# A change to a kernel

A Trainium2 kernel in Tile. Each change is traced through the code before it is run; then its result is given, and at the end why.

## The inputs

From the reference program:

~~~python
D_MODEL = 1024
BATCH = 1
SEQ = 1024
DEPTH = 2
GDN_HEADS = 4
GDN_DK = 128
GDN_DV = 128
CONV_WIDTH = 4
GDN_CHUNK = 64
ATT_HEADS = 4
ATT_DH = 128
IDX_HEADS = 4
IDX_DH = 64
TOPK_MAX = 256
Q_BLOCK = 128
GLA_HEADS = 4
GLA_DK = D_MODEL // 2 // GLA_HEADS
GLA_DV = D_MODEL // GLA_HEADS
GLA_RANK = 16
GLA_TAU = 16.0
GLA_CHUNK = 64
N_GROUPS = 4
EXPERTS_PER_GROUP = 8
N_EXPERTS = N_GROUPS * EXPERTS_PER_GROUP
TOP_K_EXPERTS = 2
D_EXPERT = 512
MOE_BLOCK = 128
ROPE_THETA = 10000.0
EPS = 1e-6
GDN_QK = GDN_HEADS * GDN_DK
GDN_V = GDN_HEADS * GDN_DV
ATT_W = ATT_HEADS * ATT_DH
EVEN_SPLITS = [GDN_QK, GDN_QK, GDN_V, GDN_V, GDN_HEADS, GDN_HEADS,
               ATT_W, ATT_W, ATT_W, IDX_HEADS * IDX_DH, IDX_DH, IDX_HEADS]
EVEN_IN = int(sum(EVEN_SPLITS))
EVEN_MIX = GDN_V + ATT_W
ODD_SPLITS = [GLA_HEADS * GLA_DK, GLA_HEADS * GLA_DK, GLA_HEADS * GLA_DV,
              GLA_HEADS * GLA_DV, GLA_RANK]
ODD_IN = int(sum(ODD_SPLITS))
ODD_MIX = GLA_HEADS * GLA_DV
~~~

The reference program's inputs, by name, type and shape:

~~~text
x: float32 [1, 1024, 1024]
c: float32 [1, 1024]
positions: int32 [1, 1024]
ada_w: float32 [2, 1024, 6144]
ada_b: float32 [2, 6144]
norm_mix: float32 [2, 1024]
norm_ffn: float32 [2, 1024]
even_w_in: float32 [1, 1024, 3916]
gdn_conv_w: float32 [1, 4, 1536]
gdn_a_log: float32 [1, 4]
gdn_dt_bias: float32 [1, 4]
gdn_out_norm: float32 [1, 128]
even_w_out: float32 [1, 1024, 1024]
gla_w_in: float32 [1, 1024, 3088]
gla_w_gate2: float32 [1, 16, 512]
gla_b_gate2: float32 [1, 512]
gla_out_norm: float32 [1, 256]
gla_w_out: float32 [1, 1024, 1024]
router_group_w: float32 [2, 1024, 4]
router_group_b: float32 [2, 4]
router_exp_w: float32 [2, 4, 1024, 8]
router_exp_b: float32 [2, 4, 8]
exp_w1: float32 [2, 32, 1024, 512]
exp_w3: float32 [2, 32, 1024, 512]
exp_w2: float32 [2, 32, 512, 1024]
final_norm: float32 [1024]
~~~

## The kernel

This version passes the check below. Parts that the changes do not touch are left out, as marked.

~~~python
import math
import itertools
from contextlib import ExitStack, nullcontext
import numpy as np
import concourse.bass as bass
import concourse.tile as tile
from concourse import mybir
F32 = mybir.dt.float32
F32R = mybir.dt.float32r
BF = mybir.dt.bfloat16
I32 = mybir.dt.int32
I16 = mybir.dt.int16
U8 = mybir.dt.uint8
AF = mybir.ActivationFunctionType
OP = mybir.AluOpType
# ... lines 16 to 18 left out
P = 128
T = 1024
NT = T // P
D = 1024
KD = D // P
# ... lines 24 to 27 left out
F4 = [P, 4, P]
def bcast(ap, n):
    return bass.AP(tensor=ap.tensor, offset=ap.offset, ap=[[0, n]] + [list(x) for x in ap.ap])
def merge(gens):
    gens = list(gens)
    while gens:
        gens = [g for g in gens if next(g, g) is not g]
        yield
def chain(gens):
    for g in gens:
        yield from g
def take_turns(gens, n=2):
    wait = list(gens)
    gens = [wait.pop(0) for _ in range(min(n, len(wait)))]
    while gens:
        g = gens.pop(0)
        if next(g, g) is not g:
            gens.append(g)
            yield
        elif wait:
            gens.insert(0, wait.pop(0))
def roll(gens, n):
    wait = list(gens)
    gens = []
    while wait or gens:
        gens += [wait.pop(0) for _ in range(min(n - len(gens), len(wait)))]
        gens = [g for g in gens if next(g, g) is not g]
        yield
def run(gen):
    for _ in gen:
        pass
def as4(p):
    return p.rearrange("p (h t) -> p h t", h=4)
def col4(x):
    return x[:, :, None].to_broadcast(F4)
class Trunk:
    def __init__(self, tc, ctx, d, out):
        self.tc, self.nc, self.ctx, self.d, self.out = tc, tc.nc, ctx, d, out
        self.cp = ctx.enter_context(tc.tile_pool(name="const", bufs=1))
        self.dram = ctx.enter_context(tc.tile_pool(name="scratch", bufs=1, space=DRAM))
        v = tc.nc.vector
        self.tt, self.ts, self.stt, self.red = v.tensor_tensor, v.tensor_scalar, v.scalar_tensor_tensor, v.tensor_reduce
        self.act, self.mm, self.tr = tc.nc.scalar.activation, tc.nc.tensor.matmul, tc.nc.tensor.transpose
    def pool(self, st, name, bufs=1, **kw):
        return st.enter_context(self.tc.tile_pool(name=name, bufs=bufs, reuse_waits="tile", **kw))
    def psum(self, st, name):
        return self.pool(st, name, space=PSUM)
    def state(self):
        self.hbuf = self.dram.tile([T, D], F32, name="hbuf")
        self.ybuf = self.dram.tile([2 * T, D], F32, name="ybuf")
        self.x2 = self.dram.tile([T, D], F32, name="x2")
        self.obuf = self.dram.tile([T, D], F32, name="obuf")
# ... lines 80 to 90 left out
        self.ts(t.bitcast(I32), y.bitcast(I32), 1, None, op0=OP.logical_shift_right)
# ... lines 92 to 108 left out
        nc, cp, ts, tt = self.nc, self.cp, self.ts, self.tt
# ... lines 110 to 169 left out
        nc, ts, stt = self.nc, self.ts, self.stt
# ... lines 171 to 199 left out
    def cond_setup(self):
# ... lines 201 to 207 left out
        self.mods = self.dram.tile([2, 6 * D], F32, name="mods")
    def ada_steps(self, rounds, wp, pp, load, wait):
        nc, cp = self.nc, self.cp
        n, total = 0, 2 * KD * len(rounds)
        w = load(0)
        for layer, g in rounds:
# ... lines 214 to 218 left out
            for k in range(KD):
                for u in range(2):
                    n += 1
                    ahead = load(n) if n < total else None
# ... lines 223 to 226 left out
                    w = ahead
# ... lines 228 to 231 left out
            for _ in range(wait):
# ... lines 233 to 244 left out
    def ada_tile(self, i, rounds):
        (layer, g), (k, u) = rounds[i // (2 * KD)], divmod(i % (2 * KD), 2)
# ... lines 247 to 251 left out
    def mod_row(self, layer, v):
        return bcast(self.mods[layer, v * D:(v + 1) * D], P)
    def normalise(self, sp, xs, junk, outs=None):
# ... lines 255 to 257 left out
        for j, x in enumerate(xs):
            self.act(junk, x, AF.Square, accum_out=ss[:, j:j + 1])
        self.rsqrt(sp, rs, ss, 1.0 / D, EPS, "nr")
        for j, x in enumerate(xs):
# ... lines 262 to 267 left out
    def mixer_norm(self, layer, get, sp, pp, tag, hh, hl):
        act, a, sh = self.act, self.acol[layer], self.mod_col(layer, 0)
        for i0 in range(0, NT, 2):
            for n, y in enumerate(get(i0)):
# ... lines 272 to 284 left out
                sl = slice(i * P, (i + 1) * P)
                act(hh[:, :, sl], hf, AF.Copy)
                self.tt(hl[:, :, sl], hf, hh[:, :, sl].bitcast(F32), op=OP.subtract)
            yield
    def load_group(self, wp, w, c0, cols, width, take=None):
# ... lines 290 to 292 left out
        for h in range(4):
            ks = slice(2 * h, 2 * h + 2)
# ... lines 295 to 299 left out
    def tok_proj(self, pp, hT, w, i, cols):
        (hh, hl), (hi, lo) = hT, w
        ps = pp.tile([P, 512], F32, name="pj", bufs=3)
        sl = slice(i * P, (i + 1) * P)
        for k in range(KD):
            self.mm3(ps[:, :cols], (hh[:, k, sl], hl[:, k, sl]), (hi[:, k, :cols], lo[:, k, :cols]), k == 0, k == KD - 1)
        return ps
    def chan_proj(self, pp, hT, w, c, u):
        (hh, hl), (hi, lo) = hT, w
        ps = pp.tile([P, 512], F32, name="pj", bufs=3)
        sl, cc = slice(u * 512, (u + 1) * 512), slice(c * P, (c + 1) * P)
        for k in range(KD):
            self.mm3(ps, (hi[:, k, cc], lo[:, k, cc]), (hh[:, k, sl], hl[:, k, sl]), k == 0, k == KD - 1)
# ... lines 313 to 338 left out
    def even_inproj(self):
        nc, tc, d = self.nc, self.tc, self.d
        tt, ts, stt, act = self.tt, self.ts, self.stt, self.act
# ... lines 342 to 345 left out
        self.qbT = self.dram.tile([4, P, T], F32, name="qbT")
        self.kbT = self.dram.tile([4, P, T], F32, name="kbT")
        W = 324
# ... lines 349 to 357 left out
        xs = [xp.tile([P, D], F32, name=f"x{i}") for i in range(NT)]
# ... lines 359 to 362 left out
        junk = xp.tile([P, D], BF, name="junk")
# ... lines 364 to 370 left out
        run(self.ada_steps([(0, 0)], ap_, pp, first, 0))
# ... lines 372 to 380 left out
        next(norm)
        self.rope_tables(hp)
        rounds = [(0, 1), (0, 2), (1, 0), (1, 1), (1, 2)]
        def later(i):
            x = ap_.tile([P, 1024], F32, name="adaw", bufs=2)
            with tc.issue_after(copied[0].ins):
                nc.gpsimd.dma_start(x, self.ada_tile(i, rounds))
            return x
        ada = self.ada_steps(rounds, ap_, pp, later, 2)
# ... lines 390 to 393 left out
        def rope(mk, x, o, i, H, E, step):
            cs = self.cos[:, i, None, None, ::step].to_broadcast([P, H, 2, E])
            sn = self.sin[:, i, None, None, ::step].to_broadcast([P, H, 2, E])
# ... lines 397 to 403 left out
        for i in range(NT):
            if i % 2 == 0:
                next(norm, None)
# ... lines 407 to 409 left out
            copied.append(nc.gpsimd.tensor_copy(r[:, 5], r[:, 4]))
# ... lines 411 to 416 left out
            if i >= 2:
                next(ada, None)
# ... lines 419 to 425 left out
        def score(i):
# ... lines 427 to 429 left out
            for u in range(n):
                c = slice(u * S // n, (u + 1) * S // n)
# ... lines 432 to 447 left out
        def conv():
            ahead = self.load_group(wp, w, 0, 256, W)
            for g in range(6):
                wg = ahead
                if g < 5:
                    ahead = self.load_group(wp, w, (g + 1) * 256, 256, W)
                for c in range(2):
# ... lines 455 to 457 left out
                    for u in range(2):
                        ps = self.chan_proj(pj, hT, wg, c, u)
                        act(xc[:, 4 + u * 512:4 + (u + 1) * 512], ps, AF.Copy)
                        next(ada, None)
# ... lines 462 to 470 left out
        for _ in self.select_keys(ep, score):
            next(cv)
        sel = self.select(ep)
        for n, _ in enumerate(cv):
            if n % 3:
                next(sel, None)
        for u in range(2):
            wg = self.load_group(wp, w, 1536 + 260 * u, 260, W)
            n = 260 if u == 0 else 252
            for i in range(NT):
# ... lines 481 to 486 left out
                next(ada, None)
                if i % 2:
                    next(sel, None)
# ... lines 490 to 498 left out
        late = []
        for dst, c0 in ((self.qbT, 2056), (self.kbT, 2568)):
            for u in range(2):
                wg = self.load_group(wp, w, c0 + u * 256, 256, W)
                for i in range(NT):
                    ps = self.tok_proj(pj, hT, wg, i, 256)
                    if len(late) == 2:
                        turn(*late.pop(0))
                    a = m2([P, 2, 2, 64], "qa")
                    rope(m2, ps[:, :256].rearrange("p (h u e) -> p h u e", h=2, u=2), a, i, 2, 64, 1)
                    late.append((a, dst[2 * u:2 * u + 2], i))
                    next(ada, None)
                    if i % 2:
                        next(sel, None)
                    if i % 4 == 0:
                        next(dec, None)
        for x in late:
            turn(*x)
        run(merge([ada, sel]))
# ... lines 518 to 529 left out
        ts = self.ts
# ... lines 531 to 544 left out
    def select(self, sp):
        nc, tt, ts, stt = self.nc, self.tt, self.ts, self.stt
# ... lines 547 to 551 left out
        def search(eng, ids):
# ... lines 553 to 555 left out
            def count(src, j, c):
                S = src.shape[-1]
                jk = sp.tile([P, T], U8, name="jk" + eng)
                if eng == "v":
                    ts(jk[:, :S], src, c[:, j:j + 1], 0.0, op0=OP.is_ge, op1=OP.add, accum_out=cnt[:, j:j + 1])
                else:
                    self.act(jk[:, :S], src, AF.Sign, bias=c[:, j:j + 1], accum_out=cnt[:, j:j + 1])
            def above(dst, p, step):
                if eng == "v":
                    o = ts(dst, p, step, None, op0=OP.add)
                else:
                    o = ts(dst, p, -1.0, 0.5 - step, op0=OP.mult, op1=OP.add)
                self.tc.keep_in_program_order(o)
            def bits(src, p):
                nc.vector.memset(p, -32768.0)
                for b in range(15, -1, -1):
                    bit = float(1 << b)
                    above(cand, p, bit)
                    for j, i in enumerate(ids):
                        count(src[i], j, cand)
# ... lines 576 to 578 left out
            for j, i in enumerate(ids):
                nc.vector.memset(tgt[:, j:j + 1], 256.0 if eng == "v" else 512.0 - (i + 1) * P)
            yield from bits(hi, ph)
            above(up, ph, 1.0)
            for j, i in enumerate(ids):
                count(hi[i], j, up)
            if eng == "v":
                tt(tgt, tgt, cnt, op=OP.subtract)
            else:
                for j, i in enumerate(ids):
                    S = (i + 1) * P
                    ts(tgt[:, j:j + 1], cnt[:, j:j + 1], -1.0, 512.0 - 2 * S, op0=OP.mult, op1=OP.add)
            for j, i in enumerate(ids):
# ... lines 592 to 597 left out
            yield from bits(lo, pl)
            for j, i in enumerate(ids):
# ... lines 600 to 612 left out
        return merge([search("v", [2, 3, 4]), search("a", [5, 6, 7])])
    def decay(self, sp, pp):
        nc, d, tt, ts, act = self.nc, self.d, self.tt, self.ts, self.act
# ... lines 616 to 627 left out
        ts(u, e, 1.0, None, op0=OP.add)
        act(g, u, AF.Ln)
        nc.vector.reciprocal(r, u)
        ts(beta, beta, 1.0, None, op0=OP.add)
# ... lines 632 to 635 left out
        tt(e, e, u, op=OP.subtract)
        tt(e, e, r, op=OP.mult)
        tt(e, g, e, op=OP.add)
# ... lines 639 to 643 left out
        for n, m in enumerate((self.tri, self.low, self.ones)):
            self.mm(ps[:, n * 32:(n + 1) * 32], m, g.rearrange("p i h -> p (i h)"), start=True, stop=True)
        act(self.gexp.rearrange("p a i h -> p (a i h)"), ps[:, :96], AF.Exp)
    def even_mix(self, values, held):
        nc, tc, d = self.nc, self.tc, self.d
        tt, ts, stt, act, mm, tr = self.tt, self.ts, self.stt, self.act, self.mm, self.tr
        g, beta, nbeta, E = self.gdec["g"], self.gdec["beta"], self.gdec["nbeta"], self.gexp
        with ExitStack() as st:
            dp = self.pool(st, "gdn")
            pg = self.psum(st, "psG")
            pre = {}
            def rotating(name, shape):
                return dp.tile(shape, F32, name=name, bufs=2)
            def carved(raws):
                at = {"qkv": (0, 0), "Y": (0, 1536), "kqT": (1, 0), "v": (1, 1024), "kn": (1, 1536), "A": (2, 0), "V": (2, 512),
                      "qn": (2, 1024), "DM": (2, 1536), "DB": (3, 0), "N": (3, 512), "R8": (3, 1024), "W8": (3, 1280),
                      "C": (3, 1536), "X8": (3, 1568), "u8": (3, 1600), "ss": (3, 1632), "rr": (3, 1640)}
                def tile(name, shape):
                    n, c = at[name]
                    x = raws[n][:, c:c + math.prod(shape[1:])]
                    if len(shape) == 2:
                        return x
                    dims = "abc"[:len(shape) - 1]
                    return x.rearrange(f"p ({' '.join(dims)}) -> p {' '.join(dims)}", **dict(zip(dims, shape[1:])))
                return tile
            def prep(i, tile=rotating):
                def g_ps():
                    return pg.tile([P, 512], F32, name=f"g{i % 2}", bufs=2)
                def t4(name):
                    return tile(name, F4)
                qkv = tile("qkv", [P, 12, P])
                nc.sync.dma_start(qkv, self.qkvT[:, :, i * P:(i + 1) * P].rearrange("c p t -> p c t"))
# ... lines 676 to 678 left out
                for n in range(2):
                    p = g_ps()
                    self.flip4(p, qkv[:, n * 4:n * 4 + 4])
                    x = t4(("qn", "kn")[n])
                    act(x, as4(p), AF.Copy)
                    raw.append(x)
                    sq = t4("Y")
                    act(sq, as4(p), AF.Square)
# ... lines 687 to 689 left out
                self.flip4(p, qkv[:, 8:12])
                v = t4("v")
                act(v, as4(p), AF.Copy)
                G = t4("Y")
                nc.gpsimd.tensor_tensor(G, self.tri[:, None, :].to_broadcast(F4), col4(g[:, i]), op=OP.mult)
                self.rsqrt(dp, rr, ss, 1.0, EPS, "gr")
# ... lines 696 to 702 left out
                act(DM, as4(p), AF.Exp)
                nc.gpsimd.affine_select(DM, DM, pattern=[[0, 4], [1, P]], compare_op=OP.is_ge, fill=0.0, base=0,
                                        channel_multiplier=-1)
                DB = t4("DB")
                nc.gpsimd.tensor_tensor(DB, DM, col4(nbeta[:, i]), op=OP.mult)
                yield
                kqT = tile("kqT", [P, 4, 2, P])
                for n, x in enumerate((kn, qn)):
                    p = g_ps()
                    self.flip4(p, x)
                    act(kqT[:, :, n], as4(p), AF.Copy)
                    yield
                nc.gpsimd.tensor_tensor(kn, kn, col4(E[:, 1, i]), op=OP.mult)
                N, A = t4("N"), t4("A")
                for b in range(2):
# ... lines 718 to 721 left out
                    tt(N[:, 2 * b:2 * b + 2], pv[:, :, 0], DB[:, 2 * b:2 * b + 2], op=OP.mult)
# ... lines 723 to 725 left out
                L, N5 = qkv[:, 0:4], qkv[:, 4:8]
                M = t4("Y")
                nc.gpsimd.tensor_tensor(M.rearrange("p h (b c) -> p h b c", c=8), N.rearrange("p h (b c) -> p h b c", c=8),
# ... lines 729 to 740 left out
                act(W8, p[:, :256].rearrange("p (h c k) -> p h c k", h=4, c=8), AF.Copy)
                X = tile("X8", [P, 4, 8])
                u = tile("u8", [P, 4, 8])
                nc.gpsimd.tensor_copy(X, self.in8[:, None, :].to_broadcast([P, 4, 8]))
                for c in range(1, 8):
                    tt(u[:, :, :c + 1], X[:, :, :c + 1], W8[:, :, c, :c + 1], op=OP.mult)
                    self.red(X[:, :, c], u[:, :, :c + 1], axis=AX.X, op=OP.add)
                    if c in (1, 3):
                        x, m = ((L, self.in32), (N5, self.in64))[c // 2]
                        nc.gpsimd.tensor_tensor(x, N, m[:, None, :].to_broadcast(F4), op=OP.mult)
                    if c % 2:
                        yield
                c32, b32 = [P, 4, 32], [P, 4, 4, 32]
                V8 = qkv[:, 8:12]
                tt(V8.rearrange("p h (b c) -> p h b c", c=8), X[:, :, None, :].to_broadcast(b8),
                   self.blk[:, None, :, None].to_broadcast(b8), op=OP.mult)
                def slots(name, n):
                    x = tile(name, F4).rearrange("p h t -> p (h t)")
                    return [x[:, k * 512 // n:(k + 1) * 512 // n].rearrange("p (h t) -> p h t", h=4) for k in range(n)]
                def small(lhs, rhs, rows=range(0, P, 32)):
                    p = g_ps()
                    for h in range(4):
                        for j in rows:
                            mm(p[j:j + 32, h * 32:(h + 1) * 32], lhs[:, h, j:j + 32], rhs[:, h], start=True, stop=True,
                               tile_position=(0, j))
                    return p[:, :P].rearrange("p (h t) -> p h t", h=4)
                D8, Dc, Tc, Vc = slots("DM", 4)
                tt(Vc.rearrange("p h (b c) -> p h b c", c=8), X[:, :, None, :].to_broadcast([P, 4, 4, 8]),
                   self.blk4[:, None, :, None].to_broadcast([P, 4, 4, 8]), op=OP.mult)
                nc.vector.transpose(D8, Vc)
                yield
                for l in range(3):
                    p = small(L, Dc if l else D8)
                    act(Tc, p, AF.Copy)
                    yield
                    p = small(V8, Tc)
                    tt(Dc, p, D8, op=OP.add)
                    yield
                nc.vector.transpose(Vc, Dc)
                V = t4("V")
                tt(V.rearrange("p h (m t) -> p h m t", m=4), Vc[:, :, None, :].to_broadcast(b32),
                   self.blk32[:, None, :, None].to_broadcast(b32), op=OP.mult)
                p = small(N5, Dc)
                act(Tc, p, AF.Copy)
                DA, Y6 = slots("DB", 2)
                a32 = [64, 4, 2, 32]
                nc.gpsimd.tensor_tensor(DA[:64].rearrange("p h (m t) -> p h m t", m=2), Dc[:64, :, None, :].to_broadcast(a32),
                                        self.blk32[:64, None, :2, None].to_broadcast(a32), op=OP.mult)
                yield
                p = small(V, Tc, (32, 96))
                act(DA[32:64, :, :32], p[32:64], AF.Copy)
                for b in (0, 64):
                    nc.vector.transpose(V[b:b + 32, :, b + 32:b + 64], p[b + 32:b + 64])
                yield
                p = g_ps()
                for h in range(4):
                    mm(p[64:, h * 64:(h + 1) * 64], N[:64, h, 64:], DA[:64, h], start=True, stop=True, tile_position=(0, 64))
                act(Y6[64:], p[64:, :256].rearrange("p (h t) -> p h t", h=4), AF.Copy)
                yield
                p = g_ps()
                for h in range(4):
                    mm(p[:64, h * 64:(h + 1) * 64], Y6[64:, h], V[64:, h, 64:], start=True, stop=True)
                act(V[:64, :, 64:], p[:64, :256].rearrange("p (h t) -> p h t", h=4), AF.Copy)
                yield
                pre[i] = v, kn, kqT, A, V
            run(merge([values, prep(0), prep(1)]))
            held.close()
            self.stream_pools(0)
            gp = self.pool(st, "att")
            kv = self.pool(st, "kv")
            pp = self.psum(st, "psB")
            kbT = kv.tile([P, 4, T], F32, name="kbT")
            vb = kv.tile([P, NT, 512], F32, name="vb")
            gn = kv.tile([P, P], F32, name="gn")
# ... lines 815 to 821 stand in the diff
                    return gp.tile(F4, F32, name=name)
                v, kd, kqT, A, V = pre.pop(i)
                p1 = s_ps()
                self.four(p1, kqT[:, :, 0], S)
                r = t4("r")
                tt(r, as4(p1), col4(E[:, 0, i]), op=OP.mult)
                tt(r, v, r, op=OP.subtract)
                yield
                p2 = s_ps()
                self.four(p2, kqT[:, :, 1], S)
                o = t4("o")
                tt(o, as4(p2), col4(E[:, 0, i]), op=OP.mult)
                yield
                p3 = s_ps()
                self.four(p3, V, r)
                vn = t4("vn")
                tt(vn, as4(p3), col4(beta[:, i]), op=OP.mult)
                yield
                if i < NT - 1:
                    p5 = s_ps()
                    self.four(p5, kd, vn)
                    tt(S, S, col4(E[:, 2, i]), op=OP.mult)
                    tt(S, S, as4(p5), op=OP.add)
                    yield
                p4 = s_ps()
                self.four(p4, A, vn)
                tt(o, o, as4(p4), op=OP.add)
                z = t4("z")
                nc.sync.dma_start(z.rearrange("p h t -> p (h t)"), self.zs[i * P:(i + 1) * P, :])
                nc.gpsimd.tensor_tensor(z, z, gn[:, None, :].to_broadcast(F4), op=OP.mult)
                yield
                act(r, o, AF.Square)
                ss = gp.tile([P, 4], F32, name="oss")
                rr = gp.tile([P, 4], F32, name="orr")
# ... lines 856 to 862 stand in the diff
            def spare(r):
# ... lines 864 to 871 stand in the diff
                w = n // nch
                mx = gp.tile([P, 4], F32, name="mx", bufs=4)
                for c in range(nch):
                    p = ta[0].tile([P, 512], F32, name=ta[1], bufs=ta[2])
                    mm(p[:, :w], qT[:, h], kbT[:, h, c * w:(c + 1) * w], start=True, stop=True)
                    nc.vector.tensor_tensor_reduce(L[:, c * w:(c + 1) * w], p[:, :w], self.nm[i][:, c * w:(c + 1) * w], 1.0,
                                                   -3e38, op0=OP.add, op1=OP.max, accum_out=mx[:, c:c + 1])
                    yield
                if nch == 2:
                    tt(mx[:, 0:1], mx[:, 0:1], mx[:, 1:2], op=OP.max)
                ts(mx[:, 2:3], mx[:, 0:1], -scale, None, op0=OP.mult)
                act(L[:, :n], L[:, :n], AF.Exp, scale=scale, bias=mx[:, 2:3], accum_out=mx[:, 3:4])
                yield
                for j0 in range(0, i + 1, 4):
                    jn = min(4, i + 1 - j0)
                    p = tb[0].tile([P, 512], F32, name=tb[1], bufs=tb[2])
                    for j in range(jn):
                        tr(p[:, j * P:(j + 1) * P], L[:, (j0 + j) * P:(j0 + j + 1) * P], self.ident)
                    act(PT[j0 // 4][:, :jn], p[:, :jn * P].rearrange("p (j t) -> p j t", j=jn), AF.Copy)
                    yield
                po = ta[0].tile([P, 512], F32, name=ta[1], bufs=ta[2])
# ... lines 893 to 932 stand in the diff
        kp = self.kp = self.pool(self.rst, f"kp{layer}", side=side)
        self.wst = ExitStack()
        self.rawp = self.pool(self.wst, f"raw{layer}", side=side)
        self.wts = kp.tile([P, NT, 2], F32, name="wts")
        self.R = kp.tile([P, NT, NE], F32, name="R")
        self.AUX = kp.tile([P, NT, NE, 3], BF, name="AUX")
        self.base = kp.tile([P, NT + 1, NE], F32, name="base")
    def block_pools(self, layer):
        side = ("left", "right")[layer]
        self.xst, self.mst = ExitStack(), ExitStack()
        self.xk = self.pool(self.xst, f"x1k{layer}", side=side)
        self.mw = self.pool(self.mst, f"mw{layer}", side=side)
        self.xs, self.added, self.turned, self.placed = [], [], [], []
    def piece(self):
        return tuple(self.mw.tile([P, D], F32R, name=n, bufs=8) for n in ("mhi", "mlo"))
    def raw(self):
        return self.rawp.tile([P, 2048], F32, name="raw", bufs=5)
    def load_out(self, w_out):
        v = w_out.rearrange("(k p) n -> p k n", p=P)
        raw = []
        for c in range(KD // 2):
            r = self.raw()
            self.nc.sync.dma_start(r.rearrange("p (k n) -> p k n", k=2), v[:, 2 * c:2 * c + 2])
            raw.append(r)
        return raw
    def tail_consts(self, layer):
        nc, d = self.nc, self.d
        self.tst = ExitStack()
        wp = self.pool(self.tst, f"tc{layer}", side=self.side)
        yield
        dma = nc.sync.dma_start
        self.gt, self.a, self.sh = (wp.tile([P, D], F32, name=n) for n in ("gtm", "af", "shf"))
        g = self.raw()[:, :D]
        dma(g, bcast(d["norm_ffn"][layer], P))
        dma(self.a, self.mod_row(layer, 4))
        dma(self.gt, self.mod_row(layer, 2))
        dma(self.sh, self.mod_row(layer, 3))
        self.stt(self.a, self.a, 1.0, g, op0=OP.add, op1=OP.mult)
        self.ac, self.sc = (wp.tile([P, KD], F32, name=n) for n in ("ac", "shc"))
        gc = wp.tile([P, KD], F32, name="gc")
        dma(gc, d["norm_ffn"][layer].rearrange("(p k) -> p k", k=KD))
        dma(self.ac, self.mods[layer, 4 * D:5 * D].rearrange("(p k) -> p k", k=KD))
        dma(self.sc, self.mods[layer, 3 * D:4 * D].rearrange("(p k) -> p k", k=KD))
        self.stt(self.ac, self.ac, 1.0, gc, op0=OP.add, op1=OP.mult)
        self.wr = wp.tile([P, KD, 36], F32, name="wr")
        dma(self.wr[:, :, 0:4], d["router_group_w"][layer].rearrange("(p k) g -> p k g", k=KD))
        for g in range(4):
            dma(self.wr[:, :, 4 + 8 * g:12 + 8 * g], d["router_exp_w"][layer, g].rearrange("(p k) e -> p k e", k=KD))
        self.rbias = wp.tile([P, 36], F32, name="rbias")
        dma(self.rbias[:, :4], bcast(d["router_group_b"][layer], P))
        dma(self.rbias[:, 4:], bcast(d["router_exp_b"][layer].rearrange("g e -> (g e)"), P))
        nc.vector.memset(self.base[:, 0], 0.0)
        tok = wp.tile([P, NT, 2], I32, name="tok")
        nc.gpsimd.iota(tok[:, :, 0], pattern=[[P, NT]], base=0, channel_multiplier=1)
        self.ts(tok[:, :, 1], tok[:, :, 0], 15, None, op0=OP.bitwise_and)
        self.ts(tok[:, :, 0], tok[:, :, 0], 4, None, op0=OP.logical_shift_right)
        self.tlo = wp.tile([P, NT], F32, name="tlo")
        self.ts(self.tlo, tok[:, :, 1], 2.0, None, op0=OP.mult)
        nc.vector.tensor_copy(self.AUX[:, :, :, 0], tok[:, :, 0:1].to_broadcast([P, NT, NE]))
        nc.vector.memset(self.AUX[:, :, :, 2], -2.0 ** 21)
    def split_out(self, raw, pool=()):
        self.wo = []
        for c in range(KD):
            r = raw[c // 2][:, (c % 2) * D:(c % 2 + 1) * D]
            h, l = self.piece()
            self.act(h, r, AF.Copy)
            (self.nc.gpsimd.tensor_tensor if c in pool else self.tt)(l, r, h.bitcast(F32), op=OP.subtract)
            self.wo.append((h, l))
            yield
    def router_bias(self):
        b = self.tq.tile([P, KD, P], F32, name="thT")
        self.nc.vector.tensor_copy(b, self.sc[:, :, None].to_broadcast([P, KD, P]))
        p = self.pq.tile([P, 512], F32, name="lg", bufs=2)
        for c in range(KD):
# ... lines 1007 to 1011 left out
    def tail_in(self, pp, i, oc):
        sp = self.tp
        x = self.xk.tile([P, D], F32, name=f"x{i}")
        with self.tc.issue_after(self.loaded.ins):
            self.nc.sync.dma_start(x, self.xin[i * P:(i + 1) * P, :])
        self.xs.append(x)
        oh, ol = self.pairs.pop() if self.pairs else self.pair()
        for u in range(2):
            p = pp.tile([P, 512], F32, name="tp", bufs=2)
            us = slice(u * 4, u * 4 + 4)
            for c in range(4):
                self.tr(p[:, c * P:(c + 1) * P], oc[:, (u * 4 + c) * P:(u * 4 + c + 1) * P], self.ident)
            self.act(oh[:, us], as4(p), AF.Copy)
            self.tt(ol[:, us], as4(p), oh[:, us].bitcast(F32), op=OP.subtract)
        return x, oh, ol, oc
    def tail_project(self, pp, i, x, oh, ol, oc):
        nc, sp, tt = self.nc, self.tq, self.tt
        m = sp.tile([P, D], F32, name="tm")
        for u in range(2):
            us = slice(u * 512, (u + 1) * 512)
# ... lines 1032 to 1038 left out
        y = oc.rearrange("p (k q) -> p k q", k=KD)
        tt(y, x.rearrange(v, k=KD), m.rearrange(v, k=KD), op=OP.add)
        self.added.append(nc.gpsimd.tensor_tensor(x, x, m, op=OP.add))
# ... lines 1042 to 1046 left out
        tt(h, y, self.a.rearrange(v, k=KD), op=OP.mult)
        self.rsqrt(sp, rs, ss, 1.0 / D, EPS, "tr")
# ... lines 1049 to 1054 left out
        self.late = y, rs
        yield
    def tail_route(self, i, y, rs):
        sp = self.tq
        hT = sp.tile([P, KD, P], F32, name="thT")
        for u in range(2):
# ... lines 1061 to 1063 left out
            t = self.act(hT[:, u * 4:u * 4 + 4], as4(p), AF.Copy)
        self.turned.append(t)
# ... lines 1066 to 1075 left out
    def route(self, i0, n):
        nc, tt, ts, stt, red, act = self.nc, self.tt, self.ts, self.stt, self.red, self.act
        rp = self.tq
        ii = slice(i0, i0 + n)
# ... lines 1080 to 1096 left out
        top, keys, k2, kt = (t([8], x) for x in ("top", "keys", "keys2", "ktop"))
        for j in range(n):
            nc.vector.max(out=top[:, j], in_=e8[:, j])
        for j in range(n):
            stt(keys[:, j], e8[:, j], top[:, j, 0:1], self.k24, op0=OP.is_equal, op1=OP.mult)
            stt(k2[:, j], e8[:, j], top[:, j, 1:2], self.k8, op0=OP.is_equal, op1=OP.mult)
        tt(keys, keys, k2, op=OP.add)
        for j in range(n):
            nc.vector.max(out=kt[:, j], in_=keys[:, j])
        both, second = t([4, 8], "both"), t([4, 8], "second")
        for x, op in ((both, OP.is_ge), (second, OP.is_equal)):
            for j in range(n):
                stt(x[:, j], keys[:, j, None, :].to_broadcast(g4), kt[:, j, 1:2], ohg[:, j, :, None].to_broadcast(g4),
# ... lines 1110 to 1123 left out
        self.placed.append(stt(self.R[:, ii].rearrange(f2), rank.rearrange(f2), 1.0, bf, op0=OP.add, op1=OP.mult))
# ... lines 1125 to 1133 left out
        ts(den, q, 1.0, None, op0=OP.add)
# ... lines 1135 to 1137 left out
    def tail(self, xin, oin, gate=None, early=None):
        nc = self.nc
        with ExitStack() as st:
# ... lines 1141 to 1146 left out
            def row(name, bufs):
                return self.tp.tile([P, D], F32, name=name, bufs=bufs)
            def load(i):
                if gate is None:
                    ocs[i] = oc = [row("oc", 2)]
                else:
                    ocs[i] = oc = [zs.pop() if zs else row("zc", 1), row("oc", 2)]
                for t, src in zip(reversed(oc), (oin, gate and gate[0])):
                    self.loaded = nc.sync.dma_start(t, src[i * P:(i + 1) * P, :])
            def first(i):
                if i + 1 < NT:
                    load(i + 1)
                oc = ocs[i][-1]
                if gate is not None:
                    z, o = early if i == 0 else ocs[i]
                    for h in range(4):
                        hs = slice(h * 256, (h + 1) * 256)
                        self.stt(oc[:, hs], o[:, hs], gate[1][:, i, h:h + 1], z[:, hs], op0=OP.mult, op1=OP.mult)
                yield
                self.cur = self.tail_in(pp, i, oc)
            self.pairs, zs = [], []
            if early:
                self.pairs, zs = [self.pair()], [row("zc", 1)]
                ocs[0] = [row("oc", 2)]
            else:
                load(0)
            with self.tc.high_priority():
                run(first(0))
            for i in range(NT):
                if i == 1:
                    self.router_bias()
                gens = [self.tail_project(pp, i, *self.cur)]
                if i + 1 < NT:
                    gens.append(first(i + 1))
                if i:
                    gens.append(self.tail_route(i - 1, *self.late))
                run(merge(gens))
            run(self.tail_route(NT - 1, *self.late))
        self.tst.close()
    def moe(self, layer):
        nc, tc, d = self.nc, self.tc, self.d
        tt, ts, stt, act, mm, tr = self.tt, self.ts, self.stt, self.act, self.mm, self.tr
        with ExitStack() as st:
# ... lines 1190 to 1194 left out
            gt = kp.tile([P, D], F32, name="gtf")
            xgs = [kp.tile([P, D], F32, name=f"xg{n}") for n in range(2)]
# ... lines 1197 to 1201 left out
            turn = itertools.cycle(range(6))
            def raw():
                return self.raw() if next(turn) < 5 else rp.tile([P, 2048], F32, name="raw6")
            def split(raw, take=(tt, tt)):
                out = []
                for u in range(2):
                    us = slice(u * 1024, (u + 1) * 1024)
# ... lines 1209 to 1211 left out
                    out.append((h, l))
                return out
            early, late = (nc.sync, nc.sync), (nc.gpsimd, nc.gpsimd)
# ... lines 1215 to 1237 left out
            def tokens(xg):
                xh = sp.tile([P, KD, P], F32R, name="xh", bufs=2)
                xl = sp.tile([P, KD, P], F32R, name="xl", bufs=2)
                for u in range(2):
# ... lines 1242 to 1245 left out
                    us = slice(u * 4, u * 4 + 4)
                    act(xh[:, us], as4(p), AF.Copy)
                    tt(xl[:, us], as4(p), xh[:, us].bitcast(F32), op=OP.subtract)
                return xh, xl
            def up(x, w):
                xh, xl = x
                p = pp.tile([P, 512], F32, name="h", bufs=3)
                for k in range(KD):
                    ks = slice((k % 2) * 512, (k % 2 + 1) * 512)
# ... lines 1255 to 1257 left out
            def gated(p1, p3):
                s = sp.tile([P, 512], F32, name="s1", bufs=2)
                act(s, p1, AF.Silu)
                hd = sp.tile(F4, F32, name="hd", bufs=2)
# ... lines 1262 to 1264 left out
            def hidden(hd):
                p = pp.tile([P, 512], F32, name="tp", bufs=2)
                self.flip4(p, hd)
                hh = sp.tile(F4, F32R, name="hh", bufs=2)
                hl = sp.tile(F4, F32R, name="hl", bufs=2)
                act(hh, as4(p), AF.Copy)
                tt(hl, as4(p), hh.bitcast(F32), op=OP.subtract)
                return hh, hl
            def y_tile():
                return rp.tile([P, D], F32, name="y", bufs=2)
# ... lines 1275 to 1277 left out
            def down(h, w, y):
                hh, hl = h
                for u in range(2):
                    us = slice(u * 512, (u + 1) * 512)
# ... lines 1282 to 1303 left out
            for e in range(NE):
                with tc.issue_after(g.ins) if e < 2 else nullcontext():
                    p3 = up(x, w3 if e == 0 else weights(e, "exp_w3", q=late if e == 1 else early))
# ... lines 1307 to 1319 left out
                scat.append(s)
# ... lines 1321 to 1325 left out
            lw = [raw() for _ in range(6)]
# ... lines 1327 to 1382 left out
            with tc.For_i(0, nv, 1) as _:
# ... lines 1384 to 1397 left out
            any = nc.values_load(nx[0:1, 1:2], min_val=0, max_val=1)
            with tc.For_i(0, any, 1) as _:
# ... lines 1400 to 1403 left out
        nc, tt, ts = self.nc, self.tt, self.ts
# ... lines 1405 to 1411 left out
        ts(xi, xi, 7, None, op0=OP.logical_shift_right)
# ... lines 1413 to 1416 left out
        tt(xb, xc, xb, op=OP.subtract)
        return xb, xc, n
    def combine(self, sp, i, bufs, alone=False):
        yt = sp.tile([P, 2, D], F32, name="yt", bufs=bufs)
# ... lines 1421 to 1429 left out
    def odd_mix(self):
        nc, tc, d = self.nc, self.tc, self.d
        tt, ts, stt, act, mm, tr = self.tt, self.ts, self.stt, self.act, self.mm, self.tr
        w = d["gla_w_in"][0]
        gv, gr, go = (self.dram.tile([T, D], F32, name=n) for n in ("gv", "gr", "go"))
# ... lines 1435 to 1437 left out
        W = 260
# ... lines 1439 to 1448 left out
        def load(take=None):
            c0, cols = next(groups, (0, 0))
# ... lines 1451 to 1460 left out
        with ExitStack() as sx:
            xp = self.pool(sx, "x1p")
            junk = xp.tile([P, D], BF, name="junk")
            def tiles(ids, alone=False):
                xs = [self.combine(xp, j, 5, alone) for j in ids]
                ys = [xp.tile([P, D], F32, name="xn", bufs=2) for _ in ids]
# ... lines 1467 to 1469 left out
            def get(i):
                if i:
                    yield from tiles((i, i + 1))
                    return
                yield from tiles((0,), True)
                w3.append(load(nc.gpsimd.tensor_tensor))
                with nullcontext():
                    yield from tiles((1,), True)
            norm = self.mixer_norm(1, get, xp, pp, "tp", hh, hl)
            next(norm)
# ... lines 1480 to 1482 left out
            for i in range(NT + 2):
                if i % 2 == 0:
                    next(norm, None)
# ... lines 1486 to 1490 left out
                if i == NT - 1:
                    ahead = load()
        self.xst.close()
        before = self.rst
# ... lines 1495 to 1536 left out
        run(merge([qk(ahead), decay()]))
# ... lines 1538 to 1548 left out
        def intra(i):
            sl = slice(i * P, (i + 1) * P)
            def t4(name, bufs=2):
                return sp.tile(F4, F32, name=name, bufs=bufs)
            def a_ps():
                return pp.tile([P, 512], F32, name="a", bufs=3)
            q, k, b = t4("q", 3), t4("k", 3), bT[:, :, sl]
            nc.sync.dma_start(q, gq[:, :, sl].rearrange("h p t -> p h t"))
            nc.sync.dma_start(k, gk[:, :, sl].rearrange("h p t -> p h t"))
# ... lines 1558 to 1605 left out
            tt(ek, b[:, :, P - 1:P].to_broadcast(F4), b, op=OP.subtract)
# ... lines 1607 to 1613 left out
            act(kd, as4(p), AF.Copy)
            nc.sync.dma_start(gkd[i], kd.rearrange("p h t -> p (h t)"))
            yield
        def intras():
            yield from roll([intra(i) for i in range(NT)], 3)
        run(merge([values_gates(), intras()]))
        wout = self.load_out(d["gla_w_out"][0])
        s2.close()
        tp = self.tail_consts(1)
        next(tp)
        with ExitStack() as sg:
            kp = self.pool(sg, "glaS")
            gp = self.pool(sg, "gla")
# ... lines 1627 to 1630 left out
            def state(i):
                at, eq, kd = (gp.tile(F4, F32, name=n, bufs=2) for n in ("at", "eq", "kd"))
                for x, src in ((at, gatt), (eq, gqe), (kd, gkd)):
                    nc.sync.dma_start(x.rearrange("p h t -> p (h t)"), src[i])
                v = gp.tile([P, 4, 256], F32, name="v", bufs=2)
                sl = slice(i * P, (i + 1) * P)
                self.loaded = nc.sync.dma_start(v.rearrange("p h e -> p (h e)"), gv[sl, :])
                o = kp.tile([P, D], F32, name="o", bufs=2)
                for u in range(2):
                    p = pp.tile([P, 512], F32, name="o", bufs=3)
                    for h in range(2):
                        hs = slice(h * 256, (h + 1) * 256)
# ... lines 1643 to 1649 left out
                for u in range(2 if i < NT - 1 else 0):
                    p = pp.tile([P, 512], F32, name="s", bufs=2)
                    for h in range(2):
                        hs = slice(h * 256, (h + 1) * 256)
# ... lines 1654 to 1657 left out
                nc.gpsimd.dma_start(go[sl, :], o)
                if i % 2:
                    ii = slice(i - 1, i + 1)
# ... lines 1661 to 1663 left out
            states = chain([state(i) for i in range(NT)])
            wg = self.wg
            for i in range(NT):
                values(3, wg, i)
                if i == 2:
                    run(tp)
                if i >= 1:
                    for _ in range(5):
                        next(states, None)
# ... lines 1673 to 1677 left out
            early = [fp.tile([P, D], F32, name=n) for n in ("zc0", "oc0")]
            for t, src in zip(early, (gr, go)):
                nc.sync.dma_start(t, src[:P, :])
            run(merge([states, self.split_out(wout)]))
        self.tail(self.x2, go, (gr, grr), early)
        sf.close()
    def even_tail(self):
        self.block_pools(0)
        run(self.split_out(self.wout, (3, 6)))
        self.tail(self.d["x"][0], self.obuf)
_INS = ["x", "c", "positions", "ada_w", "ada_b", "norm_mix", "norm_ffn", "even_w_in", "gdn_conv_w", "gdn_a_log", "gdn_dt_bias",
        "gdn_out_norm", "even_w_out", "gla_w_in", "gla_w_gate2", "gla_b_gate2", "gla_out_norm", "gla_w_out", "router_group_w",
# ... lines 1690 to 1697 left out
def final(k):
    nc, EN = k.nc, mybir.EngineType
    ptt = nc.gpsimd.tensor_tensor
    with ExitStack() as st:
        fp = k.pool(st, "fin")
        pp = k.psum(st, "psF")
        row = fp.tile([1, D], F32, name="fnr")
        nc.scalar.dma_start(row, k.d["final_norm"][None, :])
        yts = []
        for i in range(NT):
            yt = fp.tile([P, 2, D], F32, name="yt", bufs=NT)
            nc.sync.dma_start(yt, k.ybuf[i * 2 * P:(i + 1) * 2 * P, :].rearrange("(p k) d -> p k d", k=2))
            yts.append(yt)
        fn = fp.tile([P, D], F32, name="fng")
        p = pp.tile([P, D], F32, name="fn")
        for u in range(2):
            us = slice(u * 512, (u + 1) * 512)
# ... lines 1715 to 1723 left out
        def square(i):
            outs[i] = fp.tile([P, D], F32, name="fo", bufs=NT)
            k.act(outs[i], k.xs[i], AF.Square, accum_out=ss[:, i:i + 1])
        def root(i, j):
            k.rsqrt(fp, rs[:, i:j], ss[:, i:j], 1.0 / D, EPS, f"fr{i}")
# ... lines 1729 to 1784 left out
def kernel(**inputs):
    import concourse.bacc as bacc
    from concourse.bass_utils import run_bass_kernel_spmd
# ... lines 1788 to 1793 left out
    out = nc.dram_tensor("out_0_dram", (1, T, D), F32, kind="ExternalOutput").ap()
# ... lines 1795 to 1798 left out
~~~

## The check

Each version is built for the chip and then run in the instruction-level simulator with its race detector on. The run must end, and the outputs must be finite and agree with the reference within bounds. A version can fail by a data race, a semaphore race, a deadlock, NaN or inf, wrong values, a read of memory that it has not written, or a refusal by the build. The simulator fills memory that was never written with NaN and refuses most reads of bytes that still belong to an earlier tile. Tile gives a tile its slot at its first write; tiles of one tag take their slots in the order in which the code first writes them, while other ready work may be reordered; a deadlock over slots is found when the kernel is built. The race detector takes semaphore waits and drains, with what follows from them, as order. Queue order serves between TensorE's matmuls and transposes, except in the row-tile case below; on another engine it does not order a compute instruction's write after an earlier compute instruction's read, whatever the distance. It also counts as data races, when nothing orders them, two engines on one PSUM bank and 32-partition quadrant, reads included; two matmuls from different row tiles of one tiling mode into one bank and quadrant; and two Pool instructions in which different Q7 cores both read or both write the same 16 partitions, the cores being counted from each operand's start partition. A wait on an engine's compute instruction covers its earlier compute instructions. Most reads of SBUF or PSUM bytes last written under another tensor's name are refused, padding included.

## Change 1, to the kernel above

~~~diff
--- before.py
+++ after.py
@@ -815,7 +815,8 @@
             nc.scalar.dma_start(gn, bcast(d["gdn_out_norm"][0], P))
             S = kv.tile(F4, F32, name="S")
             nc.gpsimd.memset(S, 0.0)
-            def step(i, oc):
+            def step(i):
+                oc = gp.tile([P, 512], F32, name="og", bufs=2)
                 def s_ps():
                     return pp.tile([P, 512], F32, name="st", bufs=1)
                 def t4(name):
@@ -856,7 +857,8 @@
                 self.red(ss, r, axis=AX.X, op=OP.add)
                 self.rsqrt(gp, rr, ss, 1.0 / P, EPS, "go")
                 tt(o, o, col4(rr), op=OP.mult)
-                tt(as4(oc[:, :512]), o, z, op=OP.mult)
+                tt(as4(oc), o, z, op=OP.mult)
+                nc.gpsimd.dma_start(self.obuf[i * P:(i + 1) * P, :512], oc)
                 yield
             def own():
                 return gp.tile([P, T], F32, name="L", bufs=2), [gp.tile(F4, F32, name=f"PT{n}", bufs=2) for n in range(2)]
@@ -864,8 +866,7 @@
                 v = r[:, T:].rearrange("p (n j t) -> p n j t", n=2, j=4)
                 return r[:, :T], [v[:, 0], v[:, 1]]
             def head(i, h, oc, qT, ta, tb, free):
-                place = free.pop(0)
-                L, PT = place()
+                place = L, PT = free.pop(0)
                 n = (i + 1) * P
                 scale = P ** -0.5
                 nch = 1 if n <= 512 else 2
@@ -893,40 +894,72 @@
                 for j in range(i + 1):
                     mm(po[:, :P], PT[j // 4][:, j % 4], vb[:, j, h * P:(h + 1) * P], start=(j == 0), stop=(j == i))
                 nc.vector.reciprocal(mx[:, 3:4], mx[:, 3:4])
-                ts(oc[:, 512 + h * P:512 + (h + 1) * P], po[:, :P], mx[:, 3:4], None, op0=OP.mult)
+                ts(oc[:, h * P:(h + 1) * P], po[:, :P], mx[:, 3:4], None, op0=OP.mult)
                 free.append(place)
                 yield
-            def heads(i, oc, ta, tb, free):
+            def keys(i):
                 sl = slice(i * P, (i + 1) * P)
                 nc.sync.dma_start(kbT[:, :, sl], self.kbT[:, :, sl].rearrange("h p t -> p h t"))
                 nc.sync.dma_start(vb[:, i], self.vb[sl, :])
-                qT = gp.tile(F4, F32, name="qT", bufs=2)
-                nc.sync.dma_start(qT, self.qbT[:, :, sl].rearrange("h p t -> p h t"))
-                return [head(i, h, oc, qT, ta, tb, free) for h in range(4)]
+            def heads(i, free):
+                sl = slice(i * P, (i + 1) * P)
+                tiles = []
+                def make(h, ta, tb):
+                    if h == 0:
+                        while len(have) <= i:
+                            have.append(keys(len(have)))
+                        tiles.append(gp.tile([P, 512], F32, name="oc", bufs=2))
+                        tiles.append(gp.tile(F4, F32, name="qT", bufs=2))
+                        nc.sync.dma_start(tiles[1], self.qbT[:, :, sl].rearrange("h p t -> p h t"))
+                    yield from head(i, h, *tiles[:2], ta, tb, free)
+                    tiles.append(h)
+                    if len(tiles) == 6:
+                        nc.gpsimd.dma_start(self.obuf[sl, 512:], tiles[0])
+                return [lambda ta, tb, h=h: make(h, ta, tb) for h in range(4)]
+            have = []
             A0, A1 = ((pp, "at", 2), (pp, "tp", 1)), ((pg, "g0", 2), (pg, "g1", 2))
             carve = carved([self.raw() for _ in range(4)])
             r = self.raw()
-            ahead = [[prep(2), prep(3), prep(4, carve)], [prep(5), prep(6)], [prep(7)], []]
-            for a in range(0, NT, 2):
-                free = [own, own, lambda: spare(r)]
-                if a == 2:
-                    run(self.tail_consts(0))
-                if a == 4:
-                    self.wout = self.load_out(d["even_w_out"][0])
-                oc = [gp.tile([P, D], F32, name="oc", bufs=2) for _ in range(2)]
-                steps = chain([step(a, oc[0]), step(a + 1, oc[1])])
-                n = len(free)
-                if a + 2 < NT:
-                    run(merge([steps, take_turns(heads(a, oc[0], *A0, free) + heads(a + 1, oc[1], *A0, free), n),
-                               take_turns(ahead[a // 2], 3)]))
-                else:
-                    def two(n):
-                        return (lambda: (dp.tile([P, 12, P], F32, name="qkv", bufs=2)[:, :8].rearrange("p c t -> p (c t)"),
-                                         [dp.tile(F4, F32, name=x, bufs=2) for x in ("N", "DB")]))
-                    free += [two(0), two(1)]
-                    run(merge([steps, take_turns(heads(a, oc[0], *A0, free), 2), take_turns(heads(a + 1, oc[1], *A1, free), 3)]))
-                for n in range(2):
-                    nc.gpsimd.dma_start(self.obuf[(a + n) * P:(a + n + 1) * P, :], oc[n])
+            free = [own(), own(), spare(r)]
+            def all_steps():
+                for i in range(NT):
+                    while i not in pre:
+                        yield
+                    yield from step(i)
+            def all_preps():
+                yield from merge([take_turns([prep(2), prep(3), prep(5), prep(6), prep(7)], 2), prep(4, carve)])
+                def place():
+                    return (dp.tile([P, 12, P], F32, name="qkv", bufs=2)[:, :8].rearrange("p c t -> p (c t)"),
+                            [dp.tile(F4, F32, name=x, bufs=2) for x in ("N", "DB")])
+                free.extend([place(), place()])
+            def all_heads():
+                wait = [x for i in ORDER for x in heads(i, free)]
+                under, n = [], 0
+                while wait or under:
+                    while wait and free:
+                        under.append(wait.pop(0)(*(A1 if len(free) + len(under) > 3 and n % 2 else A0)))
+                        n += 1
+                        if next(under[-1], None):
+                            pass
+                    x = under.pop(0)
+                    if next(x, x) is not x:
+                        under.append(x)
+                    yield
+            ORDER = [2, 3, 7, 0, 6, 1, 4, 5]
+            gens = [all_steps(), all_preps(), all_heads()]
+            rates = [1, 2, 2]
+            late = {60: lambda: run(self.tail_consts(0)), 76: lambda: setattr(self, "wout", self.load_out(d["even_w_out"][0]))}
+            for n in itertools.count():
+                if not any(gens):
+                    break
+                if n in late:
+                    late.pop(n)()
+                for k in range(3):
+                    for _ in range(rates[k]):
+                        if gens[k] and next(gens[k], gens) is gens:
+                            gens[k] = None
+            print("rounds", n)
+            assert not late
     def stream_pools(self, layer):
         side = self.side = ("right", "left")[layer]
         self.rst = ExitStack()
~~~

### Trace

1. Hunks in order.
 - `step(i)` now makes `oc`, tag "og", [P, 512], bufs=2, in `gp`, and sends columns 0:512 of `obuf` by a gpsimd DMA.
 - `head` takes a ready tuple `L, PT` from `free` where it used to call a function.
 - The head result lands at `h * P` of a [P, 512] "oc".
 - `keys(i)` loads slices of `kbT` and `vb`; `heads` returns four lazy makers with "oc" and "qT", bufs=2 each.
 - The block loop gives way to three generators (`all_steps`, `all_preps`, `all_heads`) at rates 1, 2, 2. `tail_consts` comes at round 60 and `load_out` at round 76.

2. Space. "oc" was 2 × 4096 bytes per partition; now "og" and "oc" are 2 × 2048 each, the same 8192. L, PT, qT and mx keep their bufs. PSUM: st 1 + at 2 + tp 1 + g0 2 + g1 2 = 8 banks, unchanged. No growth.

3. Does `assert not late` hold? A head for i<4 yields 1+1+1+1 = 4 times, for i≥4 2+1+2+1 = 6. That gives 16·4 + 16·6 = 160 yields. One `next` per head is spent at its start, and the remaining 160 take one `all_heads` iteration each. At two per round the 161st `next` falls in round 80, so the loop breaks at 81. Rounds 60 and 76 are both reached, whatever the length of a prep.

4. Can Python itself fail? `under.pop(0)` needs a nonempty list: while heads wait and `free` is empty, some head holds a place and is in `under`. `have` and `ORDER` are bound before `all_heads` runs. `tiles[:2]` for h=1 is filled because h=0 gets its first `next` as soon as it is made. `len(tiles) == 6` is 2 tiles + 4 finished heads, so the DMA follows all four writes in any finish order.

5. Are keys loaded before they are read? The first block is 2: `while len(have) <= i` loads 0, 1, 2. Block 3 adds 3; block 7 adds 4 to 7; the others find them present. Scores read `kbT` to (i+1)·128 and `vb` up to j=i. Within `PT`, only `:jn` is written and only j≤i is read. No unwritten bytes.

6. Places. A tuple returns to `free` after its last reader, the po matmuls, is issued, and the next head writes the same named tiles, so Tile orders the write after those reads. `place()` makes new "qkv", "N", "DB" tiles only after every prep has been traced, and they are written under their own names.

7. Raw slots. `carve` takes 4 and `r` the fifth of bufs=5. At round 60 `g` needs a sixth tile, so it waits for a carved tile, whose readers end with prep(4) and step(4). At 76 `load_out` wants 4: three carved slots plus g's, free after the `stt`. `r`, held by heads to the end, is not needed. Steps do not wait on `raw()`, so no cycle.

8. Prep against steps. v, kn, kqT, A, V have two slots. prep(2) waits for step(0), prep(3) for step(1), prep(5) for step(2), prep(6) for step(3), prep(7) for step(5). `take_turns` starts prep(5) when prep(2) ends, and by then prep(3) has issued everything before its last yield. prep(4) advances every turn while 2 and 3 share one, so it is issued well before prep(6). Could a stalled prep hold g0 or g1 against the step that would free it? Steps use "st" and their own `gp` tags, and need only preps issued earlier. The wait chain descends to step(0), whose inputs exist.

9. A1 before the preps end? After head 0 reaches its last yield, `free` is 1 and `under` still holds the two running heads and the finished one, so the sum is 4 > 3 and head 3 takes A1. So g0 and g1 are shared between heads and preps early. Heads may wait behind a stalled prep; that prep waits only on steps. Preps may wait behind a head's tile, and that head needs place, qT, oc and mx. With three places at most three mx tiles live, under bufs=4. That leaves oc to settle.

10. oc with bufs=2: can a third block write while two are open? Running by hand: heads 0,1,2 start together; 3, 4, 5 follow as each frees. Head 3 writes po before 4, 5, and its DMA is issued before head 8 (block 7) gets near po. Heads 6, 7 end, oc(3) leaves, then head 8 writes oc(7). At the 7→0 crossing, where a short block follows a long one, 11 writes its po one iteration before 12 does. Then oc(7) leaves by DMA, 14 and 15 end, oc(0) leaves, and 16 (block 6) only then reaches po. The crossing 6→1 repeats it: 19 before 20. So each third block's first write follows the DMA of an earlier one in code order; no backward wait. qT(i)'s last reads come earlier still.

11. Five places after `free.extend`. The sum exceeds 3, so tags alternate by parity. Five running heads want five mx tiles of four. The fifth head n holds one bank of its ta, later two, waiting for mx. Heads n−1 and n−3 use the other ta and tb, and already own mx, so one of them reaches `ts` and frees a slot. When n+1 starts after n−4, its first chunk takes one bank of the other set and n−3's po still has the second. Blocks left then are about 1, 4, 5, and oc(1) is gone before oc(5) is first written. The exact moment depends on yields of `prep` in left-out lines, but all preps are already issued, so they cannot wait on head n. The crossings tried close.

12. Races. `obuf` halves are disjoint columns, and Tile orders the later read. g banks pass from prep to head only once the earlier tile's ACT or DVE reader is waited for, so neither row tiles nor two engines meet in a bank. Matmuls keep PSUM as target; no new Pool operand touches PSUM, which the Trainium skill's PSUM page forbids.

13. Weighing. No certain fault appears. The riskiest access is the fifth head's mx and PSUM hold after `free.extend`; `A1 if len(free) + len(under) > 3 and n % 2 else A0` closes it by keeping two earlier heads in the other set. The residue is a slot deadlock at build. Forecast: it passes.

Verdict before the run: it passes the check (chance of passing: 77 in 100).

### Result

The version deadlocked.

~~~text
DeadlockException: Deadlock detected!
Tile mx_8652 (needed by I-8655, InstCustomDveAnt from kernel.py::878) is waiting for a slot of tag 'mx' (without tag= or offset=, a tile's tag is its name) of pool 'att' (bufs=4); all of that tag's slots are held by mx_8335, mx_8557, mx_8591, mx_8645.
Tile at_8734 (needed by I-8735, InstMatmult from kernel.py::895) is waiting for a slot of tag 'at' (without tag= or offset=, a tile's tag is its name) of pool 'psB' (bufs=2); all of that tag's slots are held by at_8653, at_8721.
Tile g0_8816 (needed by I-8817, InstMatmult from kernel.py::895) is waiting for a slot of tag 'g0' (without tag= or offset=, a tile's tag is its name) of pool 'psG' (bufs=2); all of that tag's slots are held by g0_8743, g0_8792.
If the tiles on a line above must be live at the same time, raise bufs= for their tag or give some of them another tag.
  line 1828, in kernel: with tile.TileContext(nc) as tc:
~~~

## Trying a fix

After `free.extend([place(), place()])`, `free` has five places, so five heads run, but `mx` keeps `bufs=4`. The fifth head's line-878 reduction needs mx_8652; at_8653 and, by number order, at_8721 are its two score chunks. The head four starts earlier has the same parity, hence the same `ta`; its po, at_8734, finds both banks taken and cannot reach the `ts` that releases its mx. Step 11 relied on the other set, but tracing that head's `free.append(place)` starts another head there: g0_8743 and g0_8792 fit its chunks, queued behind mx_8652, and block the po g0_8816. So all four mx holders are stuck. The extension to five places set it off. A repair must supply one mx per place; five slots keep the added heads.

~~~diff
--- before.py
+++ after.py
@@ -872,5 +872,5 @@
                 nch = 1 if n <= 512 else 2
                 w = n // nch
-                mx = gp.tile([P, 4], F32, name="mx", bufs=4)
+                mx = gp.tile([P, 4], F32, name="mx", bufs=5)
                 for c in range(nch):
                     p = ta[0].tile([P, 512], F32, name=ta[1], bufs=ta[2])
~~~

With five slots, a new head's mx is first written only after an earlier head's `ts` in code order, so score banks no longer wait on later code. The slot adds 16 bytes per partition before padding, small beside the tiles of pool att, though its free space is not printed. qT and oc serve two blocks; the crossings 6 to 1 to 4 to 5 keep their writes behind earlier reads and DMAs. A hidden raw-slot or oc wait remains the main risk; passing is likely. Chance of passing: 85 in 100.

The patched version passed the check.

The run confirms that five `mx` slots remove the deadlock; it does not confirm each reading of a tile number, and the patched version was not run on a chip. The patch cures the fault for the check, giving up only one small slot. "A repair must supply one mx per place" is too strong, and the extension to five places was not enough by itself: the earlier kernel passed with five places and `bufs=4`.

## Why change 1 failed

The deciding rule is that tiles of one tag are first written in code order; it is a stated rule of Tile, and the message shows its result. Before the change, `free += [two(0), two(1)]` also gave five places. There `take_turns(..., 2)` on A0 and `take_turns(..., 3)` on A1 kept a head's successor on the same set, which likely kept the other set moving.

On a chip. The build stops while the instructions are being ordered, so no program exists and nothing reaches a chip.

The trace in hindsight. Step 11 reached the place, "Five running heads want five mx tiles of four", and closed it wrongly. It assumed that head n+1 takes one bank of the other set while "n−3's po still has the second". Nothing was counted for that. By the code, n+1 starts as soon as a place returns, and with two chunks it can take both "g0" slots before an older A1 head comes to `po = ta[0].tile(...)`. Tracing the turns of the five heads after `free.extend` could have shown it, though the round at which that call comes depends on left-out lines of `prep`. Step 13 then named the A0/A1 choice as the protection, when it is what spreads the stall to the second set. The patched version leaves that choice as it is and adds the missing `mx` slot.

Step 3's break at 81 counts only `all_heads`; without the lengths of the preps and steps it is a lower bound.

To carry over. When a change lets more generators be open at once, or lets a successor use another set of slots, compare the number open with `bufs` of each tag held from the first write to the last read. If the tag is short, list in code order which other slots the stalled opener and its successor take before an older one finishes.
